# A change to a kernel

A Trainium2 kernel in raw Bass. Each change is traced through the code before it is run; then its result is given, and at the end why.

## The inputs

From the reference program:

~~~python
D_MODEL = 1024
BATCH = 1
SEQ = 256
DEPTH = 2
DEC_BATCH = 1
DEC_SEQ = 256
PAST_LEN = 128
PLE_DIM = 256
N_MIXERS = 2
N_MLA_LAYERS = (DEPTH + 1) // 2
N_GDN_LAYERS = DEPTH // 2
MLA_HEADS = 8
MLA_NOPE_DIM = 128
MLA_ROPE_DIM = 64
MLA_V_DIM = 128
MLA_Q_LORA = 256
MLA_KV_LORA = 128
MLA_IN_DIM = MLA_Q_LORA + MLA_KV_LORA + MLA_ROPE_DIM
ROPE_THETA = 10000.0
Q_BLOCK = 128
GDN_HEADS = 8
GDN_DK = 128
GDN_DV = 128
GDN_CONV = 5
GDN_CHUNK = 64
GDN_QKV_DIM = 2 * GDN_HEADS * GDN_DK + GDN_HEADS * GDN_DV
GDN_IN_DIM = GDN_QKV_DIM + GDN_HEADS * GDN_DV + 4 * GDN_HEADS
N_EXPERTS = 16
D_EXPERT = 1024
EC_CAPACITY_FACTOR = 2
NORM_EPS = 1e-6
kernel_name = 'hybrid_mla_gdn_ec_encoder'
~~~

The reference program's inputs, by name, type and shape:

~~~text
x_prompt: float32 [1, 256, 1024]
x_sample: float32 [1, 256, 1024]
p_prompt: float32 [2, 1, 256, 256]
p_sample: float32 [2, 1, 256, 256]
norm_mix_g: float32 [2, 1024]
norm_ffn_g: float32 [2, 1024]
norm_ple_g: float32 [2, 1024]
final_norm_g: float32 [1024]
mla_w_in: float32 [1, 1024, 448]
mla_q_norm_g: float32 [1, 256]
mla_w_qb: float32 [1, 256, 1536]
mla_kv_norm_g: float32 [1, 128]
mla_w_kvb: float32 [1, 128, 2048]
mla_w_out: float32 [1, 1024, 1024]
gdn_w_in: float32 [1, 1024, 4128]
gdn_conv_w: float32 [1, 5, 3072]
gdn_A_log: float32 [1, 2, 8]
gdn_dt_bias: float32 [1, 2, 8]
gdn_norm_g: float32 [1, 128]
gdn_w_out: float32 [1, 1024, 1024]
moe_w_router: float32 [2, 1024, 16]
moe_w_gate: float32 [2, 16, 1024, 1024]
moe_w_up: float32 [2, 16, 1024, 1024]
moe_w_down: float32 [2, 16, 1024, 1024]
ple_w_proj: float32 [2, 256, 1024]
ple_w_gate: float32 [2, 1024, 1024]
~~~

## The kernel

This version passes the check below. Parts that the changes do not touch are left out, as marked.

~~~python
from contextlib import ExitStack
import numpy as np
import concourse.bass as bass
from concourse import mybir
P = 128
F32 = mybir.dt.float32
U32 = mybir.dt.uint32
ALU = mybir.AluOpType
ACT = mybir.ActivationFunctionType
AX_X = mybir.AxisListType.X
D = 1024
KD = D // P
NS = 2
SEQ = 256
T = NS * SEQ
NJ = T // P
NT = SEQ // P
EPS = 1e-6
HEADS = 8
NOPE, ROPE, DV = 128, 64, 128
# ... lines 21 to 29 left out
HALF = 512
# ... lines 31 to 41 left out
GH = 8
CONV = 5
GQKV = 3 * D
LEVELS = 5
QS = 4
# ... lines 47 to 49 left out
    def __init__(self, sem, name, n, readers, before=None):
        self.name, self.n, self.readers = name, n, readers
        self.filled = before.filled if before else sem(name + "_in_psum")
# ... lines 53 to 56 left out
        self.at = {}
    def full(self, count):
        return self.filled, self.past + count
# ... lines 60 to 64 left out
        before = [x for x in range(i % len(self.readers)) if self.readers[x] == r]
        return self.read[r], self.past_read[r] + (i // len(self.readers)) * per + len(before) + 1
    def wait_read(self, eng, upto):
        need = {}
        for i in range(max(0, upto + 1 - len(self.readers)), upto + 1):
            s, c = self.freed(i)
            need[self.reader(i)] = (s, c)
        for s, c in need.values():
            eng.wait_ge(s, c)
class Ring:
    def __init__(self, first=0, banks=NBANK):
        self.order, self.first, self.banks = [], first, banks
    def add(self, stage, i):
        stage.at[i] = len(self.order)
        self.order.append((stage, i))
    def bank(self, stage, i):
        return self.first + stage.at[i] % self.banks
    def claim(self, pe, stage, i):
        at = stage.at[i] - self.banks
        if at >= 0:
            before, n = self.order[at]
            s, c = before.freed(n)
            pe.wait_ge(s, c)
def trunk_kernel(nc, x_prompt, x_sample, p_prompt, p_sample, norm_mix_g, norm_ffn_g, norm_ple_g,
# ... lines 89 to 92 left out
    with ExitStack() as ctx:
# ... lines 94 to 98 left out
        misc = sb("misc", [P, 6144])
        h = sb("h", [P, NJ, D])
        xn = sb("xn", [P, NJ, D])
        xt = sb("xt", [P, KD, T])
        work = sb("work", [P, D])
        ident = sb("ident", [P, P])
# ... lines 105 to 127 left out
        psum = ctx.enter_context(nc.psum_tensor("banks", [P, NBANK, HALF], F32))
        def slot(n, k, w):
            return ring[:, n, 0:k * w].rearrange("p (k w) -> p k w", k=k)
# ... lines 131 to 173 left out
        qkv = ring[:, 0:3, :].rearrange("p a w -> p (a w)").rearrange("p (c t) -> p c t", c=24)
        knat, vnat, znat = (slot(a, NJ, D).rearrange("p j (h w) -> p j h w", h=GH) for a in (3, 4, 5))
# ... lines 176 to 180 left out
        flat_xt = xt[:, :, :].rearrange("p k t -> p (k t)")
        def units(buf, w):
# ... lines 183 to 191 stand in the diff
        c_t64, c_z6 = units(misc[:, 3072:3584], 64), units(misc[:, 3584:4096], 64)
        c_vn = units(misc[:, 4096:6144], P)
        c_s = [units(work[:, :], P), units(hid_t[:, :, :, :].rearrange("p a b w -> p (a b w)"), P)]
# ... lines 195 to 198 left out
        banks = Ring()
        AV = ["act", "dve"]
        def stage(name, n, readers, add=True, before=None):
            st = Stage(sem, name, n, readers, before)
            if add:
                for i in range(n):
                    banks.add(st, i)
            return st
# ... lines 207 to 214 left out
        s_qrt = stage("q_rope_t", 4, ["dve"], before=s_lt)
        s_sc = stage("scores", 16, ["act"], add=False)
        s_pt = stage("prob_t", 16, ["dve"], add=False)
        s_ot = stage("attn_out", 16, ["act"], add=False)
# ... lines 219 to 224 left out
        def lane(q, a):
# ... lines 226 to 239 stand in the diff
                if p >= 1:
                    for name in ("z5", "du5", "dt5", "z6"):
                        apply_banks.add(core[name], p - 1)
                if p >= 2:
                    for a in range(4):
                        apply_banks.add(core["st" if p % 2 == 0 else "qs"], 4 * (p // 2 - 1) + a)
                if p >= 1:
                    apply_banks.add(core["du6"], p - 1)
                    order = ["vn", "av"] if p % 2 else ["ks", "vn", "av"] if p < QS else ["ks", "qs", "vn", "av"]
                    for name in order:
                        for a in range(4):
                            apply_banks.add(core[name], 4 * ((p - 1) // 2 if name in ("ks", "qs") else p - 1) + a)
        class Layer:
            pass
        def piece(kind, n, kh):
            if kind == "down":
                return (6 * n + 8 if n < NE - 1 else NPIECE - 2) + kh
            first = 6 * n - 2 if n else 0
# ... lines 258 to 274 left out
        for l in range(2):
# ... lines 276 to 279 left out
            if l == 1:
                s_xt1 = stage("xt", KD, AV, before=prev.s_pxt)
# ... lines 282 to 284 left out
                s_qkv = stage("gdn_qkv", 24, ["act"], add=False)
                s_nrm = stage("qk_squares", 4, ["dve"], add=False)
                s_nt = stage("qk_squares_t", 1, ["dve"], add=False)
                for c in range(24):
# ... lines 289 to 293 left out
                    if c in (5, 9, 13, 17):
# ... lines 295 to 311 stand in the diff
            L.s_xt = stage("ffn_xt", KD, AV, before=s_xt1 if l else s_xt0)
            L.s_lg = stage("router", 1, ["dve"], before=prev and prev.s_ib)
# ... lines 314 to 327 left out
        loaded = [sem(f"slot{n}_loaded") for n in range(NSLOT)]
# ... lines 329 to 333 left out
        gdn_in, alog_in = sem("w_ba_in"), sem("alog_in")
        conv_done, silu_q, sq16 = (sem(x) for x in ("conv_done", "qkv_silu", "head_squares"))
        sums_done, kfac_done, lb_done = sem("sums_done"), sem("k_factors"), sem("beta_log")
        ba_exp, ba_dve, fac_done, masks = sem("ba_exp"), sem("ba_dve"), sem("factors"), sem("masks")
        gm_done, atm_done, m32_done, mc_done, u1_init, t1_done, uf_done, t64_done, zeroed = (
# ... lines 339 to 365 left out
        def wait_use(eng, key):
            s, c = use[key]
            eng.wait_ge(s, c)
# ... lines 369 to 444 left out
        def _(pool):
# ... lines 446 to 478 left out
            pool.dma_start(ffn_gains[:, :, :], norm_ffn_g.rearrange("l (a p k) -> p (l a) k", a=2, k=4)).then_inc(tab_in, 16)
# ... lines 480 to 491 stand in the diff
                    if q >= 2:
                        pool.wait_ge(*core["z6"].full(q - 1))
                    for a in range(4):
                        d, s, n, j = lane(q, a)
                        g = fac[:, F_G, j, 8 * d + 4 * f:8 * d + 4 * f + 4].unsqueeze(2).to_broadcast([P, 4, P])
                        pool.tensor_tensor(c_m[q % 2][:, 4 * a:4 * a + 4, :],
# ... lines 498 to 521 stand in the diff
            gdn_pool()
# ... lines 523 to 538 left out
        def norm_act(act, name, j):
            i = norm_no[name]
            for f in range(2):
# ... lines 542 to 544 left out
                act.activation(junk, h[:, j, f * HALF:(f + 1) * HALF], ACT.Square, scale=1.0 / 32, accum_out=s).then_inc(sq_done, 1)
# ... lines 546 to 558 left out
        def xt_out(eng, which, st, row, from_=None):
# ... lines 560 to 570 left out
        def _(act):
# ... lines 572 to 630 left out
            def gdn_act():
# ... lines 632 to 647 left out
                for c in range(25):
                    if c < 24:
                        act.wait_ge(*s_qkv.full(c + 1))
# ... lines 651 to 654 left out
                        act.activation(pad[:, c % 2, :, 2:258],
                                       psum[:, banks.bank(s_qkv, c), :].rearrange("p (s w) -> p s w", s=NS), ACT.Copy).then_inc(s_qkv.freed(c)[0], 1)
                    if c:
                        act.wait_ge(conv_done, c)
                        act.activation(qkv[:, c - 1, :].rearrange("p (s w) -> p s w", s=NS), cacc[:, (c - 1) % 2, :, :],
                                       ACT.Silu).then_inc(silu_q, 1)
                        if c <= 16:
                            act.wait_ge(silu_q, c)
                            if c > 4:
                                act.wait_ge(*s_nrm.full((c - 1) // 4))
                            act.activation(sqb[:, (c - 1) % 4, :], qkv[:, c - 1, :], ACT.Square).then_inc(sq16, 1)
                act.wait_ge(sums_done, 1)
# ... lines 667 to 681 stand in the diff
                    act.wait_ge(*core[name].full(i + 1))
                    return psum[:, ring_.bank(core[name], i), :].rearrange("p (u w) -> p u w", w=w)
                def exp_decay(q, a):
                    d, s, n, j = lane(q, a)
                    src = bank(build_banks, "decay", 4 * q + a, P)
                    if q:
                        act.wait_ge(atm_done, 4 * (q - 1) + a + 1)
                        core["kk"].wait_read(act, 4 * (q - 1) + a)
                    for g in range(4):
                        c = 8 * d + 4 * (q // 2) + g
                        ins = act.activation(c_et[:, 4 * a + g, :], src[:, g, :], ACT.Exp, bias=fac[:, F_LB, j, c:c + 1])
                    ins.then_inc(core["decay"].freed(4 * q + a)[0], 1)
                def start_level(q):
                    if q >= 2:
                        act.wait_ge(*core["dt5"].full(q - 1))
# ... lines 697 to 719 stand in the diff
                    ins.then_inc(t64_done, 1)
                    if q:
                        act.wait_ge(*core["vn"].full(4 * q))
                    for g in range(4):
                        gs = slice(32 * g, 32 * g + 32)
                        ins = act.activation(c_u[gs, :, gs], c_u1[q % 2][gs, :, :], ACT.Copy)
                    ins.then_inc(uf_done, 1)
                def join64(q):
# ... lines 728 to 730 left out
                    act.activation(c_t64[64:96, :, 32:64], src[64:96, 8:16, :], ACT.Copy).then_inc(core["dt5"].freed(q)[0], 1)
                def keep(ring_, name, i, dst, w):
                    act.activation(dst, bank(ring_, name, i, w), ACT.Copy).then_inc(core[name].freed(i)[0], 1)
                def square_out(f, a):
                    j = lane(2 * f + 1, a)[3]
                    core["qs" if f == 0 else "av"].wait_read(act, a if f == 0 else 12 + a)
# ... lines 737 to 742 left out
                def root_out(f, a):
                    j = lane(2 * f + 1, a)[3]
                    act.wait_ge(o_sq, 16 * f + 4 * a + 4)
# ... lines 746 to 756 stand in the diff
                    if live:
                        spread_u(p, 0)
                    if p:
                        keep(apply_banks, "z5", prev, c_z5, 32)
# ... lines 761 to 771 stand in the diff
                        keep(apply_banks, "z6", prev, c_z6, 64)
                        if p == QS:
# ... lines 774 to 789 stand in the diff
                    if p in (1, 2):
                        exp_decay(p + 1, 1)
# ... lines 792 to 798 left out
                    if p in (1, 2):
                        exp_decay(p + 1, 3)
                    if live:
# ... lines 802 to 809 stand in the diff
# ... lines 810 to 886 left out
        def _(pe):
            def turn_xn(st, name, late=None):
# ... lines 889 to 893 left out
                order = [k for k in range(KD) if banks.bank(st, k) < 6] + [k for k in range(KD) if banks.bank(st, k) >= 6]
# ... lines 895 to 902 left out
            def product(st, i, lhs, rhs, n, cols, after=None, banks=banks):
                banks.claim(pe, st, i)
                for k in range(n):
                    if after:
                        pe.wait_ge(*after.freed(k))
                    mm = pe.matmul(psum[:, banks.bank(st, i), 0:cols], lhs(k), rhs(k), start=(k == 0), stop=(k == n - 1))
                mm.then_inc(st.filled, 1)
# ... lines 910 to 967 left out
            def score_pair(i):
# ... lines 969 to 976 left out
                for qh in range(2):
# ... lines 978 to 980 left out
                    for hd in heads:
                        r0 = ROPE * (hd % 2)
# ... lines 983 to 1011 left out
            def gdn_pe():
# ... lines 1013 to 1015 left out
                for c in range(24):
                    if c % 4 == 0:
                        wait_use(pe, f"gdn_in{c // 4}")
# ... lines 1019 to 1022 left out
                    if c == 2:
                        pe.wait_ge(ba_dve, 3)
                        banks.claim(pe, s_cum, 0)
                        for a, masks_ in enumerate(((TRI_LE, TRI_GE), (TRI_GT, TRI_LT))):
                            for d in range(2):
                                c0 = 32 * (2 * a + d)
                                mm = pe.matmul(psum[:, banks.bank(s_cum, 0), c0:c0 + 32], tri[:, masks_[d], :], fac[:, F_G, :, 8 * d:8 * d + 8],
                                               start=True, stop=True)
                        mm.then_inc(s_cum.filled, 1)
                    if c in (5, 9, 13, 17):
# ... lines 1033 to 1038 left out
                        mm.then_inc(s_nrm.filled, 1)
                    if c == 20:
                        s_nrm.wait_read(pe, 3)
                        banks.claim(pe, s_nt, 0)
# ... lines 1043 to 1060 stand in the diff
                    for g in range(4):
                        o = psum[:, ring_.bank(st, i), g * P:(g + 1) * P]
                        mm = pe.matmul(o, lhs(g), rhs(g), start=True, stop=True)
                    mm.then_inc(st.filled, 1)
                def build_kk(q, a):
                    d, s, n, j = lane(q, a)
                    i, c0, tok = 4 * q + a, GH + 4 * (q // 2), slice(j * P, (j + 1) * P)
                    pe.wait_ge(gm_done, i + 1)
                    build_banks.claim(pe, core["decay"], i)
# ... lines 1070 to 1080 stand in the diff
                        pe.wait_ge(m32_done, 4 * q + 4)
                    level_banks.claim(pe, st, i)
# ... lines 1083 to 1093 stand in the diff
                                          c_t1[q % 2][:, 4 * a:4 * a + 4, :].rearrange("p u w -> p (u w)"), ident[:, :])
                    mm.then_inc(st.filled, 1)
                def level_d(q, v):
# ... lines 1097 to 1099 left out
                    level_banks.claim(pe, st, i)
# ... lines 1101 to 1107 stand in the diff
                    return [(2 * x, 2 * x + 1) if u < 8 else (2 * x + 1, 2 * x) for x in range(2)]
                def part(g):
# ... lines 1110 to 1116 stand in the diff
                            mm = pe.matmul(psum[part(b), apply_banks.bank(st, q), 32 * u:32 * u + 32],
                                           c_m[q % 2][part(a), u, part(b)], c_t1[q % 2][part(a), u, :], start=True, stop=True)
                    mm.then_inc(st.filled, 1)
                def du5(q):
# ... lines 1121 to 1127 left out
                    mm.then_inc(st.filled, 1)
                def dt5(q):
# ... lines 1130 to 1135 left out
                    mm.then_inc(st.filled, 1)
                lo, hi = slice(0, 64), slice(64, P)
                def z6(q):
# ... lines 1139 to 1146 left out
                    mm.then_inc(st.filled, 1)
                def du6(q):
# ... lines 1149 to 1157 left out
                    mm.then_inc(st.filled, 1)
                def four_heads(q, a):
                    return slice(4 * (q // 2), 4 * (q // 2) + 4)
                def with_state(name, q, a):
                    d, s, n, j = lane(q, a)
                    i, c0 = 4 * (q // 2) + a, (GH if name == "ks" else 0) + 4 * (q // 2)
# ... lines 1164 to 1166 left out
                def new_values(q, a):
# ... lines 1168 to 1171 left out
                    four(apply_banks, "vn", 4 * q + a, lambda g: c_u[:, 4 * a + g, :], lambda g: vnat[:, j, 4 * (q // 2) + g, :])
# ... lines 1173 to 1188 stand in the diff
                    build = p in (1, 2)
                    if live:
                        level_turn(p, 0)
                        level_z(p, 1)
# ... lines 1193 to 1213 stand in the diff
# ... lines 1214 to 1216 left out
                    if live:
                        level_d(p, 2)
# ... lines 1219 to 1225 stand in the diff
                        level_turn(p, 2)
# ... lines 1227 to 1229 left out
                            with_state("ks", prev, a)
# ... lines 1231 to 1236 stand in the diff
                    if live:
# ... lines 1238 to 1240 left out
                            with_state("qs", prev, a)
# ... lines 1242 to 1247 stand in the diff
                        level_turn(p, 3)
                        level_z(p, 4)
# ... lines 1250 to 1259 stand in the diff
                    banks.claim(pe, s_gt, k)
                    for j in range(NJ):
                        mm = pe.transpose(psum[:, banks.bank(s_gt, k), j * P:(j + 1) * P], o_acc[:, j, k, :], ident[:, :])
                    mm.then_inc(s_gt.filled, 1)
                s_gt.wait_read(pe, KD - 1)
# ... lines 1265 to 1269 left out
            for l in LAYERS:
# ... lines 1271 to 1282 left out
                mm.then_inc(L.s_at.filled, 1)
                pe.wait_ge(top_done, l + 1)
                banks.claim(pe, L.s_gt, 0)
                pe.transpose(psum[0:32, banks.bank(L.s_gt, 0), 0:32], topv[:, :], ident[0:32, 0:32]).then_inc(L.s_gt.filled, 1)
# ... lines 1287 to 1298 left out
                def gather(q):
                    for kp in range(4):
# ... lines 1301 to 1309 left out
                        for k in range(2):
                            for s in range(NS):
                                o = psum[:, 6 + kp % 2, k * 256 + s * P:k * 256 + (s + 1) * P]
                                c0 = (2 * kp + k) * P
# ... lines 1314 to 1413 left out
        def _(dve):
# ... lines 1415 to 1555 left out
            def gdn_dve():
# ... lines 1557 to 1582 left out
                for c in range(24):
# ... lines 1584 to 1608 left out
                    if c == 21:
                        dve.wait_ge(*s_nt.full(1))
                        dve.tensor_scalar(sums.rearrange("p j (x g) -> p j x g", g=4),
                                          psum[:, banks.bank(s_nt, 0), :].rearrange("p (j g x) -> p j x g", j=NJ, g=4)[:, :, 0:4, :],
                                          EPS, None, ALU.add).then_inc(s_nt.freed(0)[0], 1)
                        s_nt.wait_read(dve, 0)
# ... lines 1615 to 1621 left out
                dve.tensor_tensor(lb, lb, kfac[:, 1, :, :].unsqueeze(2).to_broadcast([P, NJ, 2, GH]), ALU.subtract).then_inc(lb_done, 1)
                by_chunk = fac[:, F_KG, :, :].rearrange("p (s n) c -> p s (n c)", s=NS)
                for i in range(GH):
# ... lines 1625 to 1631 stand in the diff
                    return psum[:, ring_.bank(core[name], i), :].rearrange("p (u w) -> p u w", w=w)
                def done(name, i, ins):
                    ins.then_inc(core[name].freed(i)[0], 1)
                def make_m(q, a):
                    i, us = 4 * q + a, slice(4 * a, 4 * a + 4)
# ... lines 1637 to 1647 stand in the diff
                    for s, c in ready:
                        dve.wait_ge(s, c)
                    dve.transpose(c_t1[q % 2].rearrange("p u w -> p (u w)"), c_u1[q % 2].rearrange("p u w -> p (u w)")).then_inc(t1_done, 1)
# ... lines 1651 to 1658 left out
                def turn_z(q, v):
                    i = 4 * q + v - 1
                    dve.wait_ge(*core["z"].full(i + 1))
                    done("z", i, dve.transpose(c_zs.rearrange("p a g w -> p (a g w)"), psum[:, level_banks.bank(core["z"], i), :]))
# ... lines 1663 to 1669 stand in the diff
                    done("d", i, ins)
                    turn_level(q, [core["d"].freed(i)])
# ... lines 1672 to 1710 left out
                def add_av(q, a):
# ... lines 1712 to 1715 left out
                        done("av", i, dve.tensor_copy(o, src))
                        return
                    core["av"].wait_read(dve, 4 * (q - 1) + 3)
                    if q == 3:
                        core["qs"].wait_read(dve, 4 + a)
                    done("av", i, dve.tensor_tensor(o, o, src, ALU.add))
                def gate_out(f, a):
                    j = lane(2 * f + 1, a)[3]
                    hs = slice(4 * f, 4 * f + 4)
                    dve.wait_ge(o_sqrt, 4 * f + a + 1)
                    link(dve.reciprocal(fac[:, F_Y, j, hs], fac[:, F_Y, j, hs]))
                    for g in range(4):
                        c = 4 * f + g
                        ins = dve.scalar_tensor_tensor(out=o_acc[:, j, c, :], in0=o_acc[:, j, c, :], scalar=fac[:, F_Y, j, c:c + 1],
                                                       in1=znat[:, j, c, :], op0=ALU.mult, op1=ALU.mult)
                    ins.then_inc(gated, 1)
# ... lines 1732 to 1756 stand in the diff
                    if live:
                        merge(p, 2)
# ... lines 1759 to 1765 stand in the diff
                        turn_z(p, 3)
# ... lines 1767 to 1772 stand in the diff
                    if live:
                        merge(p, 3)
# ... lines 1775 to 1792 stand in the diff
# ... lines 1793 to 1933 left out
~~~

## The check

Each version is built for the chip and then run in the instruction-level simulator with its race detector on. The run must end, and the outputs must be finite and agree with the reference within bounds. A version can fail by a data race, a semaphore race, a deadlock, NaN or inf, wrong values, a read of memory that it has not written, or a refusal by the build. The simulator fills memory that was never written with NaN and refuses most reads of bytes that still belong to an earlier tile.

## Change 1, to the kernel above

~~~diff
--- before.py
+++ after.py
@@ -183,9 +183,10 @@
             return buf.rearrange("p (u w) -> p u w", w=w)
         c_m = [units(ring[:, 2, 2048 * a:2048 * a + 2048], P) for a in range(2)]
         c_u, c_et = units(ring[:, 6, 0:2048], P), units(ring[:, 6, 2048:4096], P)
+        flat_xn = xn[:, :, :].rearrange("p j d -> p (j d)")
         c_at = [units(ring[:, 7, 2048 * a:2048 * a + 2048], P) for a in range(2)]
-        c_m32 = units(flat_xt[:, 0:2048], P)
-        c_ux = flat_xt[:, 2048:4096].rearrange("p (a g w) -> p a g w", a=4, g=4)
+        c_m32 = [units(b[:, 0:2048], P) for b in (flat_xn, flat_xt)]
+        c_ux = [b[:, 2048:4096].rearrange("p (a g w) -> p a g w", a=4, g=4) for b in (flat_xn, flat_xt)]
         c_u1, c_t1 = ([units(misc[:, o + 512 * a:o + 512 * a + 512], 32) for a in range(2)] for o in (0, 1024))
         c_zs = misc[:, 2048:2560].rearrange("p (a g w) -> p a g w", a=4, g=4)
         c_mc, c_z5 = units(misc[:, 2560:3072], 32), units(misc[:, 3584:4096], 32)
@@ -226,14 +227,33 @@
             d, s, m = a // 2, a % 2, q % 2
             n = m if d == 0 else 1 - m
             return d, s, n, NT * s + n
+        def t1_at(q, v):
+            if v == 0:
+                return max(5 * q, 1)
+            if v == LEVELS - 1:
+                return 5 * q + (6 if q + 1 < QS else 5)
+            return 5 * q + 1 + v
+        def masked(q, a):
+            if q == 0:
+                return c_s[a // 2][:, 4 * (a % 2):4 * (a % 2) + 4, :]
+            return c_at[q % 2][:, 4 * a:4 * a + 4, :]
         def core_rings():
+            for i in range(8):
+                apply_banks.add(s_z, i)
+            for st in (s_kt, s_vt):
+                for i in range(GH):
+                    natural_banks.add(st, i)
+            for a in range(4):
+                build_banks.add(core["decay"], a)
+                build_banks.add(core["kk"], a)
             for q in range(QS):
                 for v in range(1, LEVELS):
                     for name in ("ut", "z", "d"):
                         level_banks.add(core[name], 4 * q + v - 1)
-                for a in range(4):
-                    build_banks.add(core["decay"], 4 * q + a)
-                    build_banks.add(core["kk"], 4 * q + a)
+                if q + 1 < QS:
+                    for a in range(4):
+                        build_banks.add(core["decay"], 4 * q + 4 + a)
+                        build_banks.add(core["kk"], 4 * q + 4 + a)
                 for a in range(4):
                     build_banks.add(core["qk"], 4 * q + a)
             for p in range(QS + 1):
@@ -295,17 +315,17 @@
                         banks.add(s_nrm, (c - 5) // 4)
                     if c == 20:
                         banks.add(s_nt, 0)
-                s_z = stage("gdn_z", 8, ["act"], before=s_qkv)
-                s_kt = stage("k_natural", GH, ["dve"], before=s_qrt)
-                s_vt = stage("v_natural", GH, ["act"], before=s_z)
+                s_z = stage("gdn_z", 8, ["act"], add=False, before=s_qkv)
+                s_kt = stage("k_natural", GH, ["dve"], add=False, before=s_qrt)
+                s_vt = stage("v_natural", GH, ["act"], add=False, before=s_ot)
                 follows = {"decay": s_vt, "kk": s_kt, "qk": s_bat, "st": s_cum, "ks": s_ba}
                 core = {name: stage("core_" + name, n, [reader], add=False, before=follows.get(name)) for name, n, reader in (
                     ("decay", 16, "act"), ("kk", 16, "dve"), ("qk", 16, "dve"), ("z", 16, "dve"), ("ut", 16, "act"),
                     ("d", 16, "dve"), ("z5", 4, "act"), ("du5", 4, "dve"), ("dt5", 4, "act"), ("z6", 4, "act"),
                     ("du6", 4, "dve"), ("ks", 8, "dve"), ("vn", 16, "act"), ("av", 16, "dve"), ("qs", 8, "dve"),
                     ("st", 8, "act"))}
-                level_banks, build_banks, apply_banks = Ring(0, 2), Ring(2, 3), Ring(5, 3)
-                core_rings(); print("pos", len(banks.order) % 8, [ (st.name, i, banks.bank(st,i)) for st,i in banks.order[-30:]])
+                level_banks, build_banks, apply_banks, natural_banks = Ring(0, 2), Ring(2, 3), Ring(5, 3), Ring(0, 5)
+                core_rings()
                 s_av = core["av"]
                 s_gt = stage("gdn_out_t", KD, AV, before=s_v)
                 s_go = stage("gdn_proj", 2 * NJ, ["dve"], before=s_mo)
@@ -480,12 +500,8 @@
             pool.dma_start(alog[:, 0, :], gdn_A_log.rearrange("l d h -> (l d h)").partition_broadcast(P)).then_inc(alog_in, 16)
             pool.dma_start(alog[:, 1, :], gdn_dt_bias.rearrange("l d h -> (l d h)").partition_broadcast(P)).then_inc(alog_in, 16)
             def gdn_pool():
-                pool.wait_ge(fac_done, 1)
-                pool.wait_ge(*s_z.full(8))
-                pool.wait_ge(*s_vt.full(GH))
-                for buf in (c_m32, c_u, c_t64):
-                    pool.memset(buf, 0.0)
-                pool.memset(c_ux, 0.0).then_inc(zeroed, 1)
+                pool.wait_ge(*s_xt1.full(KD))
+                pool.memset(flat_xn, 0.0).then_inc(zeroed, 1)
                 pool.wait_ge(zeroed, 1)
                 def decay_terms(q):
                     f = q // 2
@@ -498,24 +514,39 @@
                                            tri[:, TRI_LE if d == 0 else TRI_GE, :].unsqueeze(1).to_broadcast([P, 4, P]),
                                            g, ALU.mult).then_inc(gm_done, 1)
                 def spread_m(q):
-                    if q:
+                    if q >= 2:
                         pool.wait_ge(*core["z"].full(4 * q))
                     core["kk"].wait_read(pool, 4 * q + 3)
                     pool.wait_ge(gm_done, 4 * q + 4)
                     for g in range(4):
                         gs = slice(32 * g, 32 * g + 32)
-                        pool.tensor_copy(c_m32[gs, :, gs], c_m[q % 2][gs, :, gs]).then_inc(m32_done, 1)
+                        pool.tensor_copy(c_m32[min(q, 1)][gs, :, gs], c_m[q % 2][gs, :, gs]).then_inc(m32_done, 1)
                     pool.wait_ge(m32_done, 4 * q + 4)
                 def mask_decay(q):
                     for a in range(4):
                         d, s, n, j = lane(q, a)
                         core["decay"].wait_read(pool, 4 * q + a)
-                        if q >= 2:
-                            pool.wait_ge(*core["av"].full(4 * (q - 2) + a + 1))
-                        pool.tensor_tensor(c_at[q % 2][:, 4 * a:4 * a + 4, :],
+                        if q == 3:
+                            pool.wait_ge(*core["av"].full(4 + a + 1))
+                        pool.tensor_tensor(masked(q, a),
                                            tri[:, TRI_LE if d == 0 else TRI_GE, :].unsqueeze(1).to_broadcast([P, 4, P]),
                                            c_et[:, 4 * a:4 * a + 4, :], ALU.mult).then_inc(atm_done, 1)
-                for q in range(QS):
+                pool.wait_ge(fac_done, 1)
+                pool.wait_ge(*s_vt.full(GH))
+                decay_terms(0)
+                decay_terms(1)
+                pool.memset(c_t64, 0.0)
+                pool.wait_ge(*s_z.full(4))
+                pool.memset(c_u, 0.0).then_inc(zeroed, 1)
+                pool.wait_ge(zeroed, 2)
+                spread_m(0)
+                mask_decay(0)
+                pool.wait_ge(*s_z.full(8))
+                pool.memset(flat_xt, 0.0).then_inc(zeroed, 1)
+                pool.wait_ge(zeroed, 3)
+                spread_m(1)
+                mask_decay(1)
+                for q in range(2, QS):
                     decay_terms(q)
                     spread_m(q)
                     mask_decay(q)
@@ -667,15 +698,15 @@
                 act.activation(kfac[:, 0, :, :], sums[:, :, GH:], ACT.Sqrt).then_inc(kfac_done, 1)
                 act.activation(kfac[:, 1, :, :], sums[:, :, GH:], ACT.Ln).then_inc(kfac_done, 1)
                 act.wait_ge(kfac_done, 2)
-                for i in range(8):
+                def gate_in(i):
                     f, j = i // 4, i % 4
                     act.wait_ge(*s_z.full(i + 1))
-                    act.activation(znat[:, j, 4 * f:4 * f + 4, :], psum[:, banks.bank(s_z, i), :].rearrange("p (h w) -> p h w", h=4),
+                    act.activation(znat[:, j, 4 * f:4 * f + 4, :], psum[:, apply_banks.bank(s_z, i), :].rearrange("p (h w) -> p h w", h=4),
                                    ACT.Silu).then_inc(s_z.freed(i)[0], 1)
-                for i in range(GH):
+                def values_in(i):
                     act.wait_ge(*s_vt.full(i + 1))
                     for j in range(NJ):
-                        ins = act.activation(vnat[:, j, i, :], psum[:, banks.bank(s_vt, i), j * P:(j + 1) * P], ACT.Copy,
+                        ins = act.activation(vnat[:, j, i, :], psum[:, natural_banks.bank(s_vt, i), j * P:(j + 1) * P], ACT.Copy,
                                              scale=kfac[:, 0, j, i:i + 1])
                     ins.then_inc(s_vt.freed(i)[0], 1)
                 def bank(ring_, name, i, w):
@@ -697,23 +728,25 @@
                     act.activation(c_u1[q % 2], diag32[:, :].unsqueeze(1).to_broadcast([P, 16, 32]), ACT.Copy).then_inc(u1_init, 1)
                     core["kk"].wait_read(act, 4 * q + 3)
                     if q:
-                        act.wait_ge(t1_done, 5 * (q - 1) + 1)
+                        act.wait_ge(t1_done, t1_at(q - 1, 0))
                     for g in range(4):
                         gs = slice(32 * g, 32 * g + 32)
                         ins = act.activation(c_mc[gs, :, :], c_m[q % 2][gs, :, gs], ACT.Copy)
                     ins.then_inc(mc_done, 1)
                 def spread_u(q, v):
                     src = bank(level_banks, "ut", 4 * q + v, 32).rearrange("p (a g) w -> p a g w", a=4)
-                    if q == 0 and v == 0:
-                        act.wait_ge(zeroed, 1)
+                    if q < 2 and v == 0:
+                        act.wait_ge(zeroed, 1 if q == 0 else 3)
                     for h_ in range(4):
                         hs = slice(32 * h_, 32 * h_ + 32)
-                        ins = act.activation(c_ux[hs, :, :, hs], src[hs, :, :, :], ACT.Copy)
+                        ins = act.activation(c_ux[min(q, 1)][hs, :, :, hs], src[hs, :, :, :], ACT.Copy)
                     ins.then_inc(core["ut"].freed(4 * q + v)[0], 1)
                 def end_levels(q):
-                    act.wait_ge(t1_done, 5 * q + 5)
+                    act.wait_ge(t1_done, t1_at(q, LEVELS - 1))
                     if q:
                         act.wait_ge(*core["z6"].full(q))
+                    if q == 0:
+                        act.wait_ge(zeroed, 2)
                     for g in range(4):
                         gs, u0 = slice(32 * g, 32 * g + 32), 8 * (g // 2)
                         ins = act.activation(c_t64[gs, :, 32 * (g % 2):32 * (g % 2) + 32], c_t1[q % 2][gs, u0:u0 + 8, :], ACT.Copy)
@@ -746,11 +779,19 @@
                     for c in range(4 * f, 4 * f + 4):
                         ins = act.activation(fac[:, F_Y, j, c:c + 1], fac[:, F_X, j, c:c + 1], ACT.Sqrt, bias=sums[:, j, c:c + 1])
                     ins.then_inc(o_sqrt, 1)
-                s_z.wait_read(act, 7)
+                gate_in(0)
+                for i in range(4):
+                    values_in(i)
+                gate_in(1)
+                for i in range(4, GH):
+                    values_in(i)
+                gate_in(2)
+                gate_in(3)
                 act.wait_ge(lb_done, 1)
                 for a in range(4):
                     exp_decay(0, a)
                 start_level(0)
+                gate_in(4)
                 for p in range(QS + 1):
                     live, prev = p < QS, p - 1
                     m_prev = prev % 2
@@ -761,11 +802,9 @@
                         if p == QS:
                             square_out(0, 0)
                     else:
-                        exp_decay(1, 0)
+                        gate_in(5)
                     if p:
                         join64(prev)
-                    else:
-                        exp_decay(1, 1)
                     if live:
                         spread_u(p, 1)
                     if p:
@@ -774,16 +813,18 @@
                             square_out(0, 1)
                             square_out(0, 2)
                     else:
-                        exp_decay(1, 2)
+                        exp_decay(1, 0)
+                        exp_decay(1, 1)
                     if p >= 2 and p % 2 == 0:
                         for a in range(4):
                             keep(apply_banks, "st", 4 * (p // 2 - 1) + a, c_s[a // 2][:, 4 * (a % 2):4 * (a % 2) + 4, :], P)
-                    if p == 0:
-                        exp_decay(1, 3)
                     if p in (1, 2):
                         exp_decay(p + 1, 0)
                     if live:
                         spread_u(p, 2)
+                    if p == 0:
+                        exp_decay(1, 2)
+                        exp_decay(1, 3)
                     if p and m_prev == 0:
                         for a in (0, 1):
                             keep(apply_banks, "vn", 4 * prev + a, c_vn[:, 4 * a:4 * a + 4, :], P)
@@ -802,8 +843,12 @@
                         spread_u(p, 3)
                     if p + 1 < QS:
                         start_level(p + 1)
+                    if p == 0:
+                        gate_in(6)
                     if live:
                         end_levels(p)
+                    if p == 0:
+                        gate_in(7)
                 square_out(0, 3)
                 for a in range(4):
                     root_out(0, a)
@@ -1043,18 +1088,34 @@
                         for j in range(NJ):
                             mm = pe.transpose(psum[:, banks.bank(s_nt, 0), j * P:(j + 1) * P], head_ss[:, j * P:(j + 1) * P], ident[:, :])
                         mm.then_inc(s_nt.filled, 1)
-                for i in range(8):
+                def gate_part(i, k0, k1):
                     f, j = i // 4, i % 4
-                    if j == 0:
-                        wait_use(pe, f"gdn_in{6 + f}")
-                    product(s_z, i, lambda k: xt[:, k, j * P:(j + 1) * P], lambda k: slot(6 + f, KD, HALF)[:, k, :], KD, HALF)
-                for st, c0 in ((s_kt, GH), (s_vt, 2 * GH)):
-                    pe.wait_ge(silu_q, c0 + GH)
-                    for i in range(GH):
-                        banks.claim(pe, st, i)
+                    if k0 == 0:
+                        if j == 0:
+                            wait_use(pe, f"gdn_in{6 + f}")
+                        apply_banks.claim(pe, s_z, i)
+                    for k in range(k0, k1):
+                        mm = pe.matmul(psum[:, apply_banks.bank(s_z, i), :], xt[:, k, j * P:(j + 1) * P], slot(6 + f, KD, HALF)[:, k, :],
+                                       start=(k == 0), stop=(k == KD - 1))
+                    if k1 == KD:
+                        mm.then_inc(s_z.filled, 1)
+                def natural(st, c0, first):
+                    for i in range(first, first + 4):
+                        pe.wait_ge(silu_q, c0 + i + 1)
+                        natural_banks.claim(pe, st, i)
                         for j in range(NJ):
-                            mm = pe.transpose(psum[:, banks.bank(st, i), j * P:(j + 1) * P], qkv[:, c0 + i, j * P:(j + 1) * P], ident[:, :])
+                            mm = pe.transpose(psum[:, natural_banks.bank(st, i), j * P:(j + 1) * P], qkv[:, c0 + i, j * P:(j + 1) * P], ident[:, :])
                         mm.then_inc(st.filled, 1)
+                s_qkv.wait_read(pe, 23)
+                s_nt.wait_read(pe, 0)
+                natural(s_kt, GH, 0)
+                gate_part(0, 0, KD)
+                natural(s_kt, GH, 4)
+                natural(s_vt, 2 * GH, 0)
+                gate_part(1, 0, KD)
+                natural(s_vt, 2 * GH, 4)
+                gate_part(2, 0, KD)
+                gate_part(3, 0, KD)
                 def four(ring_, name, i, lhs, rhs):
                     st = core[name]
                     ring_.claim(pe, st, i)
@@ -1070,11 +1131,10 @@
                     pe.matmul(psum[:, build_banks.bank(core["decay"], i), :], tri[:, TRI_GT if d == 0 else TRI_LT, :],
                               c_m[q % 2][:, 4 * a:4 * a + 4, :], start=True, stop=True).then_inc(core["decay"].filled, 1)
                     four(build_banks, "kk", i, lambda g: qkv[:, c0 + g, tok], lambda g: qkv[:, c0 + g, tok])
-                def build_qk(q):
-                    for a in range(4):
-                        d, s, n, j = lane(q, a)
-                        c0, tok = 4 * (q // 2), slice(j * P, (j + 1) * P)
-                        four(build_banks, "qk", 4 * q + a, lambda g: qkv[:, GH + c0 + g, tok], lambda g: qkv[:, c0 + g, tok])
+                def build_qk(q, a):
+                    d, s, n, j = lane(q, a)
+                    c0, tok = 4 * (q // 2), slice(j * P, (j + 1) * P)
+                    four(build_banks, "qk", 4 * q + a, lambda g: qkv[:, GH + c0 + g, tok], lambda g: qkv[:, c0 + g, tok])
                 def level_z(q, v):
                     i, st = 4 * q + v - 1, core["z"]
                     if v == 1:
@@ -1083,11 +1143,11 @@
                     b = level_banks.bank(st, i)
                     for u in range(16):
                         r0, c0 = 32 * (u % 4), P * (u // 4)
-                        mm = pe.matmul(psum[r0:r0 + 32, b, c0:c0 + P], c_t1[q % 2][:, u, :], c_m32[:, u, :], start=True, stop=True)
+                        mm = pe.matmul(psum[r0:r0 + 32, b, c0:c0 + P], c_t1[q % 2][:, u, :], c_m32[min(q, 1)][:, u, :], start=True, stop=True)
                     mm.then_inc(st.filled, 1)
                 def level_turn(q, v):
                     i, st = 4 * q + v, core["ut"]
-                    pe.wait_ge(t1_done, 5 * q + v + 1)
+                    pe.wait_ge(t1_done, t1_at(q, v))
                     level_banks.claim(pe, st, i)
                     for a in range(4):
                         mm = pe.transpose(psum[:, level_banks.bank(st, i), a * P:(a + 1) * P],
@@ -1101,7 +1161,7 @@
                     b = level_banks.bank(st, i)
                     for a in range(4):
                         for g in range(4):
-                            mm = pe.matmul(psum[32 * g:32 * g + 32, b, a * P:(a + 1) * P], c_zs[:, a, g, :], c_ux[:, a, g, :],
+                            mm = pe.matmul(psum[32 * g:32 * g + 32, b, a * P:(a + 1) * P], c_zs[:, a, g, :], c_ux[min(q, 1)][:, a, g, :],
                                            start=True, stop=True)
                     mm.then_inc(st.filled, 1)
                 def pairs(u):
@@ -1110,7 +1170,7 @@
                     return slice(32 * g, 32 * g + 32)
                 def z5(q):
                     st = core["z5"]
-                    pe.wait_ge(t1_done, 5 * q + 5)
+                    pe.wait_ge(t1_done, t1_at(q, LEVELS - 1))
                     apply_banks.claim(pe, st, q)
                     for u in range(16):
                         for a, b in pairs(u):
@@ -1173,16 +1233,14 @@
                 def attend(q, a):
                     core["vn"].wait_read(pe, 4 * q + a)
                     core["qk"].wait_read(pe, 4 * q + a)
-                    four(apply_banks, "av", 4 * q + a, lambda g: c_at[q % 2][:, 4 * a + g, :], lambda g: c_vn[:, 4 * a + g, :])
+                    four(apply_banks, "av", 4 * q + a, lambda g: masked(q, a)[:, g, :], lambda g: c_vn[:, 4 * a + g, :])
                 def new_state(q, a):
                     d, s, n, j = lane(q, a)
                     four(apply_banks, "st", 4 * (q // 2) + a, lambda g: knat[:, j, 4 * (q // 2) + g, :], lambda g: c_vn[:, 4 * a + g, :])
-                s_z.wait_read(pe, 7)
-                s_kt.wait_read(pe, GH - 1)
                 s_vt.wait_read(pe, GH - 1)
                 for a in range(4):
                     build_kk(0, a)
-                build_qk(0)
+                gate_part(4, 0, KD)
                 for p in range(QS + 1):
                     live, prev = p < QS, p - 1
                     odd = prev % 2
@@ -1193,21 +1251,22 @@
                     if p:
                         z5(prev)
                     else:
-                        build_kk(1, 0)
+                        gate_part(5, 0, 5)
                     if live:
                         level_d(p, 1)
                     if p:
                         du5(prev)
                         dt5(prev)
                     else:
-                        build_kk(1, 1)
+                        gate_part(5, 5, KD)
                     if live:
                         level_turn(p, 1)
                         level_z(p, 2)
                     if p:
                         z6(prev)
                     else:
-                        build_kk(1, 2)
+                        gate_part(6, 0, 2)
+                        build_kk(1, 0)
                     if p >= 2:
                         for a in range(4):
                             if p % 2 == 0:
@@ -1219,7 +1278,8 @@
                     if p:
                         du6(prev)
                     else:
-                        build_kk(1, 3)
+                        gate_part(6, 2, 4)
+                        build_kk(1, 1)
                     if build:
                         build_kk(p + 1, 0)
                     if live:
@@ -1231,6 +1291,9 @@
                     elif p:
                         for a in (0, 1):
                             new_values(prev, a)
+                    else:
+                        gate_part(6, 4, 6)
+                        build_kk(1, 2)
                     if build:
                         build_kk(p + 1, 1)
                         build_kk(p + 1, 2)
@@ -1242,6 +1305,9 @@
                     if p:
                         for a in range(4) if odd else (2, 3):
                             new_values(prev, a)
+                    else:
+                        gate_part(6, 6, KD)
+                        build_kk(1, 3)
                     if build:
                         build_kk(p + 1, 3)
                     if live:
@@ -1250,10 +1316,16 @@
                     if p:
                         for a in range(4):
                             attend(prev, a)
+                    else:
+                        gate_part(7, 0, 4)
                     if live:
+                        build_qk(p, 0)
+                        build_qk(p, 1)
                         level_d(p, 4)
-                    if p + 1 < QS:
-                        build_qk(p + 1)
+                        if p == 0:
+                            gate_part(7, 4, KD)
+                        build_qk(p, 2)
+                        build_qk(p, 3)
                 core["av"].wait_read(pe, 15)
                 for k in range(KD):
                     pe.wait_ge(gated, NJ if k < 4 else 2 * NJ)
@@ -1625,7 +1697,7 @@
                     dve.wait_ge(*s_kt.full(i + 1))
                     k_fac = by_chunk[:, :, i:i + 25:24].unsqueeze(3).to_broadcast([P, NS, NT, P])
                     dve.tensor_tensor(knat[:, :, i, :].rearrange("p (s n) w -> p s n w", s=NS), k_fac,
-                                      psum[:, banks.bank(s_kt, i), :].rearrange("p (s n w) -> p s n w", s=NS, n=NT),
+                                      psum[:, natural_banks.bank(s_kt, i), :].rearrange("p (s n w) -> p s n w", s=NS, n=NT),
                                       ALU.mult).then_inc(s_kt.freed(i)[0], 1)
                 def bank(ring_, name, i, w):
                     dve.wait_ge(*core[name].full(i + 1))
@@ -1637,11 +1709,10 @@
                     core["decay"].wait_read(dve, i)
                     done("kk", i, dve.scalar_tensor_tensor(out=c_m[q % 2][:, us, :], in0=bank(build_banks, "kk", i, P), scalar=-1.0,
                                                            in1=c_et[:, us, :], op0=ALU.mult, op1=ALU.mult))
-                def make_at(q):
-                    for a in range(4):
-                        i, at = 4 * q + a, c_at[q % 2][:, 4 * a:4 * a + 4, :]
-                        dve.wait_ge(atm_done, i + 1)
-                        done("qk", i, dve.tensor_tensor(at, at, bank(build_banks, "qk", i, P), ALU.mult))
+                def make_at(q, a):
+                    i, at = 4 * q + a, masked(q, a)
+                    dve.wait_ge(atm_done, i + 1)
+                    done("qk", i, dve.tensor_tensor(at, at, bank(build_banks, "qk", i, P), ALU.mult))
                 def block(v, d):
                     return blocks[:, 2 * v + d, :].unsqueeze(1).to_broadcast([P, 8, 32])
                 def turn_level(q, ready):
@@ -1663,7 +1734,7 @@
                 def merge(q, v):
                     i = 4 * q + v - 1
                     src = bank(level_banks, "d", i, 32)
-                    dve.wait_ge(t1_done, 5 * q + v)
+                    dve.wait_ge(t1_done, t1_at(q, v - 1))
                     for d in range(2):
                         us = slice(8 * d, 8 * d + 8)
                         ins = dve.copy_predicated(c_u1[q % 2][:, us, :], block(v, d), src[:, us, :])
@@ -1732,25 +1803,20 @@
                 for a in range(4):
                     make_m(0, a)
                 level_0(0)
-                make_at(0)
                 for p in range(QS + 1):
                     live, prev = p < QS, p - 1
                     odd = prev % 2
                     build = p in (1, 2)
                     if live:
                         turn_z(p, 1)
-                    if p == 0:
-                        make_m(1, 0)
                     if live:
                         merge(p, 1)
                     if p:
                         join5(prev)
-                    else:
-                        make_m(1, 1)
                     if live:
                         turn_z(p, 2)
                     if p == 0:
-                        make_m(1, 2)
+                        make_m(1, 0)
                     if p == 3:
                         for a in range(4):
                             add_qs(1, a)
@@ -1759,7 +1825,7 @@
                     if p:
                         join6(prev)
                     else:
-                        make_m(1, 3)
+                        make_m(1, 1)
                     if build:
                         make_m(p + 1, 0)
                     if live:
@@ -1767,6 +1833,8 @@
                     if p and odd:
                         for a in range(4):
                             rhs(prev, a)
+                    if p == 0:
+                        make_m(1, 2)
                     if build:
                         make_m(p + 1, 1)
                         make_m(p + 1, 2)
@@ -1775,18 +1843,21 @@
                     if p == QS:
                         for a in range(4):
                             add_qs(prev, a)
-                    if build:
+                    if p + 1 < QS and (build or p == 0):
                         make_m(p + 1, 3)
                     if live:
                         turn_z(p, 4)
                     if p:
                         for a in range(4):
                             add_av(prev, a)
-                    if live:
-                        merge(p, 4)
                     if p + 1 < QS:
                         level_0(p + 1)
-                        make_at(p + 1)
+                    if live:
+                        make_at(p, 0)
+                        make_at(p, 1)
+                        merge(p, 4)
+                        make_at(p, 2)
+                        make_at(p, 3)
                 for a in range(4):
                     gate_out(0, a)
                 for a in range(4):
~~~

### Trace

1. The diff in order.
- Buffers: `c_m32` and `c_ux` become pairs over `flat_xn` (q=0) and `flat_xt` (q≥1).
- New `t1_at` and `masked`. `masked(0,a)` lies in `c_s`.
- Rings: `s_z` leads `apply_banks` (5-7), `s_kt`/`s_vt` use `natural_banks` (0-4), and build order changes. `s_vt` now follows `s_ot`, and a `print` goes.
- Pool: the memsets split into three `zeroed` steps, and `decay_terms(1)` comes early.
- ACT: `gate_in` and `values_in` interleave, and `exp_decay(1,*)` moves later.
- PE: `gate_part`, `natural` and per-lane `build_qk`. `s_z.wait_read` and `s_kt.wait_read` go.
- DVE: `make_at` per lane, `level_0(p+1)` before `merge(p,4)`, and `make_m(1,*)` later.

2. Does `t1_at` match DVE order? `level_0(0)` gives 1, and merges (0,1..3) give 2,3,4. `level_0(1)` gives 5 and `merge(0,4)` gives 6. Then 7,8,9, `level_0(2)`=10, `merge(1,4)`=11. Last: `level_0(3)`=15, `merge(2,4)`=16, 17..19, `merge(3,4)`=20. The function gives `t1_at(0,0)`=1, (0,1)=2, (0,4)=6, (1,0)=5, (1,1)=7, (1,4)=11, (3,0)=15, (3,4)=20. All agree. All printed increments are on DVE, whose queue the Trainium skill calls strict FIFO.

3. Can the earlier `level_0(q+1)` overwrite a live `c_t1`? For q=1, `c_t1[0]` was read by `z5(0)` and `end_levels(0)`. `start_level(2)` follows `end_levels(0)` on ACT and waits `dt5.full(1)`, which PE issues after `z5(0)`. `level_0` needs its `mc_done`/`u1_init`; the waiting lines are left out and unchanged. `c_mc` is rewritten only after `t1_at(q-1,0)`, so it is no longer being read.

4. PSUM handover from `banks`. `s_qkv.wait_read(pe, 23)` and `s_nt.wait_read(pe, 0)` cover the last entries, and `s_nrm.wait_read(pe, 3)` stands before nt. Older entries are recycled by claims eight places on. Banks 0-7 are free.

5. Is the lost `s_kt.wait_read` covered? Natural positions: kt 0..7, vt 8..15, five banks. vt4 at 12 claims position 7, which is kt7. Then `s_vt.wait_read(pe, GH - 1)` covers ACT's reads before level and build rings start. Closed by that claim.

6. Is the lost `s_z.wait_read` covered? z5(0) is at position 8 of three banks and claims position 5; du5 claims 6 and dt5 claims 7. Gates 6 and 7 claim gates 3 and 4, read by `gate_in(3)` and `gate_in(4)` before the loop. Gate 6 is split over four pieces in bank 5, while the matmuls between go to banks 0-4, so no `start` clears its bits. Gate 7 in bank 6 likewise.

7. Build ring: decay/kk 0..3 take 0..7, decay/kk 4..7 take 8..15, qk0..3 take 16..19, decay8 takes 20. PE emission is the same: `build_kk(0,*)`, `build_kk(1,*)`, `build_qk(0,*)`, then `build_kk(2,*)`. Later, `build_qk(1)` precedes `build_kk(3)`, and `build_qk(3)` comes at p=3. `build_qk(0,3)` claims position 16, freed by `make_at(0,0)`, which sits before `merge(0,4)`. `build_qk(0,0)` is before `level_d(0,4)`, so `merge(0,4)` does not block it.

8. Does p=0 deadlock? PE: turn0, z1, gate5 part, d1, gate5 end. ACT does `spread_u(0,0)` then `gate_in(5)`; d1 needs only the former. `build_kk(1,0)` follows z2, and ACT's `exp_decay(1,0)` follows `spread_u(0,1)`. `exp_decay(1,1)` needs `build_kk(1,1)`, which follows `level_d(0,2)`. That needs DVE `turn_z(0,2)`, placed before `make_m(1,0)`. kk7 at 15 claims decay6 at 12, read after `spread_u(0,2)`; decay7 claims kk5, read by `make_m(1,1)`. `make_m(1,3)` precedes `turn_z(0,4)`, and PE has issued `build_kk(1,3)` before `level_turn(0,3)`. `level_0(1)` needs `start_level(1)`, which needs `spread_u(0,3)` and kk 7 read, both earlier. `gate_in(6)` and `gate_in(7)` depend on earlier PE work. No cycle appears.

9. Pool progress: `mask_decay(0)` comes before `s_z.full(8)`, so `exp_decay(1,a)` gets atm 1..4 while gate 7 is outstanding. `mask_decay(1)` waits for gate 7, and its first consumers are `make_at(1,*)` and `exp_decay(2,0)` at p=1. `decay_terms(2)` waits `z6.full(1)`, issued before `build_kk(2,0)`. It proceeds.

10. Slots 6 and 7 as weights. `c_et` is written after `gate_in(3)` waits `s_z.full(4)`, and `c_u` is cleared after the same count. `c_at[1]` is written after `s_z.full(8)`. `c_m` overlays the v part of qkv, and `s_vt.full(GH)` stands before both `decay_terms`. `flat_xt` is cleared after all gates.

11. `masked(0,a)` in `c_s` (work, hid_t): four units of 128 match [P,4,P]. The first `keep` of "st" into `c_s` is at p=2 after `st` full, which PE issues after `attend(0)` at p=1; MATMULs complete in order per the Trainium skill's TensorE page. For q=3, `c_at[1]` waits `av.full(5..8)`; for q=2, `c_at[0]` had no reader. Earlier users of work sit before Pool's `s_vt` wait as far as printed.

12. Is `flat_xn` free once `s_xt1.full(KD)` is reached? PE's transposes of xn are then complete. If `o_acc` aliases xn (its definition is left out), its first write, `add_av(0)` at p=1, needs `attend(0)` on PE after every q=0 `level_z` and `level_d`. Whether convolution scratch aliases xn is left out; no printed line shows it.

13. Zeroing: `spread_u(0,0)` waits 1, `spread_u(1,0)` waits 3, and `end_levels(0)` waits 2, after Pool's `c_t64` and `c_u` memsets. Each Q7 core runs its shares in sequence, so the second completion covers the first. `spread_m(1)` uses the other buffer, and q=2 waits `z.full(8)`.

14. Semaphore chain: z and vt now interleave, so `s_vt` needed another chain; `s_ot` has an act reader as well and "decay" follows `s_vt`. Whether another stage already follows `s_ot` is in left-out lines; none printed does. `natural` waits `silu_q` c0+i+1, the exact count for `qkv[c0+i]`.

15. Weighing: no fault is found in the printed lines. The riskiest new access is the early memset of xn and its use for q=0, closed by `pool.wait_ge(*s_xt1.full(KD))` with left-out aliases remaining. Next is the swap of `level_0(p+1)` and `merge(p,4)`, closed by `t1_at`. The forecast is a pass.

Verdict before the run: it passes the check (chance of passing: 81 in 100).

### Result

The version passed the check. It also gave the right result on a Trainium2 chip.

## Why change 1 passed

A near version failed with a data race:

~~~text
RaceCondition: Single-core race (core 0)
WRITE(misc) without proper synchronization with prior op READ(misc) which is Activation instruction #462, but this WRITE is only synchronized with Activation instructions through #456.
Prior Instruction I-1565 : ACT Activation out=[dt.float32@ring_set+24576:[[32768, 32], [128, 16], [1, 32]]] in=[dt.float32@misc_set:[[6144, 32], [1, 512]], 0, 1, 0] func=ActivationFunctionType.Copy 
Current Instruction I-9432 : DVE CopyPredicated wait:S[t_level_done]>=4 out=[dt.float32@misc_set:[[6144, 128], [1, 256]]] in=[dt.uint8@blocks_set+256:[[320, 128], [0, 8], [1, 32]], dt.float32@banks_set+512:[[4096, 128], [1, 256]]] 
~~~

From that version to this one:

~~~diff
--- before.py
+++ after.py
@@ -228,4 +228,10 @@
             n = m if d == 0 else 1 - m
             return d, s, n, NT * s + n
+        def t1_at(q, v):
+            if v == 0:
+                return max(5 * q, 1)
+            if v == LEVELS - 1:
+                return 5 * q + (6 if q + 1 < QS else 5)
+            return 5 * q + 1 + v
         def masked(q, a):
             if q == 0:
@@ -723,5 +729,5 @@
                     core["kk"].wait_read(act, 4 * q + 3)
                     if q:
-                        act.wait_ge(t1_done, 5 * (q - 1) + 1)
+                        act.wait_ge(t1_done, t1_at(q - 1, 0))
                     for g in range(4):
                         gs = slice(32 * g, 32 * g + 32)
@@ -737,5 +743,5 @@
                     ins.then_inc(core["ut"].freed(4 * q + v)[0], 1)
                 def end_levels(q):
-                    act.wait_ge(t1_done, 5 * q + 5)
+                    act.wait_ge(t1_done, t1_at(q, LEVELS - 1))
                     if q:
                         act.wait_ge(*core["z6"].full(q))
@@ -1142,5 +1148,5 @@
                 def level_turn(q, v):
                     i, st = 4 * q + v, core["ut"]
-                    pe.wait_ge(t1_done, 5 * q + v + 1)
+                    pe.wait_ge(t1_done, t1_at(q, v))
                     level_banks.claim(pe, st, i)
                     for a in range(4):
@@ -1165,5 +1171,5 @@
                 def z5(q):
                     st = core["z5"]
-                    pe.wait_ge(t1_done, 5 * q + 5)
+                    pe.wait_ge(t1_done, t1_at(q, LEVELS - 1))
                     apply_banks.claim(pe, st, q)
                     for u in range(16):
@@ -1729,5 +1735,5 @@
                     i = 4 * q + v - 1
                     src = bank(level_banks, "d", i, 32)
-                    dve.wait_ge(t1_done, 5 * q + v)
+                    dve.wait_ge(t1_done, t1_at(q, v - 1))
                     for d in range(2):
                         us = slice(8 * d, 8 * d + 8)
~~~

The riskiest place is the last level of a chunk. DVE now runs `level_0(p + 1)` before `merge(p, 4)`, so increment 5 of `t1_done` comes from `level_0(1)`, and `merge(0, 4)` gives 6. `end_levels(0)` copies `c_u1[0]` into `c_u` and must wait for 6. `act.wait_ge(t1_done, t1_at(q, LEVELS - 1))` does so, since `t1_at(0, 4)` is 0 + 6.

The near version kept `5 * q + 5`, that is 5. ACT could then read `c_u1[0]` while `copy_predicated` of `merge(0, 4)` was still to write it. The message matches. The ACT Copy reads 512 words at the start of `misc` on 32 partitions and writes `ring_set+24576`, the start of slot 6, which is `c_u`. The DVE CopyPredicated waits `t_level_done` >= 4, the count that `merge(0, 3)` gives and that `merge(0, 4)` waits for, and writes the first 256 words of the same buffer. `z5` had the same wait of 5; the message does not name it.

The rule, from the code: a wait must carry at least the number its producer's increment has in the new issue order, unless an earlier wait on its engine already covers it. For the last chunk no `level_0` intervenes, so `t1_at(3, 4)` is 15 + 5 = 20.

The trace in hindsight. The forecast was right. Step 2 decided it: it numbers the `t1_done` increments in DVE order and finds `t1_at(0,4)`=6, and step 3 covers the earlier overwrite of `c_t1`. The recounts hold: natural position 12 claims 7, apply position 8 claims 5, build position 19 claims 16, kk7 at 15 claims decay6 at 12. Steps 3, 11, 12 and 14 rested partly on left-out lines: the waits inside `level_0`, earlier users of `work`, what aliases `xn`, and whether another stage follows `s_ot`. The simulator pass settles these for the checker. The separate chip run gave the right result, which shows no harm in that run but does not prove each ordering.

To carry over. When two producers that increment one semaphore swap places, renumber every wait on that semaphore, first and last trips included, since an old count can be met by the other producer's increment.
